# A change to a kernel

A Trainium2 kernel in raw Bass. Each change is traced through the code before it is run; then its result is given, and at the end why.

## The inputs

From the reference program:

~~~python
D_MODEL = 1024
BATCH = 1
SEQ = 256
DEPTH = 2
N_HEADS = 8
HEAD_DIM = 64
QK_WIDTH = 2 * N_HEADS * HEAD_DIM
V_WIDTH = N_HEADS * 2 * HEAD_DIM
Q_BLOCK = 128
ATTN_SCALE = HEAD_DIM ** -0.5
CONV_WIDTH = 31
D_FF = 3584
N_EXPERTS = 8
TOP_K = 2
PLE_DIM = 256
N_EVEN = (DEPTH + 1) // 2
N_ODD = DEPTH // 2
NORM_EPS = 1e-6
LN_EPS = 1e-5
kernel_name = 'hybrid_diffattn_conformer_moe_ple'
~~~

The reference program's inputs, by name, type and shape:

~~~text
x: float32 [1, 256, 1024]
p: float32 [2, 1, 256, 256]
mix_norm_g: float32 [2, 1024]
ffn_norm_g: float32 [2, 1024]
attn_w_qkv: float32 [1, 1024, 3072]
attn_w_o: float32 [1, 1024, 1024]
attn_g_q: float32 [1, 2, 64]
attn_g_k: float32 [1, 2, 64]
attn_lam_q1: float32 [1, 64]
attn_lam_k1: float32 [1, 64]
attn_lam_q2: float32 [1, 64]
attn_lam_k2: float32 [1, 64]
attn_g_sub: float32 [1, 128]
conv_w_pw1: float32 [1, 1024, 2048]
conv_b_pw1: float32 [1, 2048]
conv_w_dw: float32 [1, 31, 1024]
conv_b_dw: float32 [1, 1024]
conv_ln_g: float32 [1, 1024]
conv_ln_b: float32 [1, 1024]
conv_w_pw2: float32 [1, 1024, 1024]
conv_b_pw2: float32 [1, 1024]
ffn_w_gate: float32 [1, 1024, 3584]
ffn_w_up: float32 [1, 1024, 3584]
ffn_w_down: float32 [1, 3584, 1024]
moe_w_router: float32 [1, 1024, 8]
moe_b_router: float32 [1, 8]
moe_w_gate: float32 [1, 8, 1024, 3584]
moe_w_up: float32 [1, 8, 1024, 3584]
moe_w_down: float32 [1, 8, 3584, 1024]
ple_w_proj: float32 [2, 256, 1024]
ple_norm_g: float32 [2, 1024]
ple_gate_norm_g: float32 [2, 1024]
ple_w_gate: float32 [2, 1024, 1024]
~~~

## The kernel

This version passes the check below. Parts that the changes do not touch are left out, as marked.

~~~python
from contextlib import ExitStack
import concourse.bass as bass
from concourse import mybir
F32 = mybir.dt.float32
F32R = mybir.dt.float32r
I32 = mybir.dt.int32
ACT = mybir.ActivationFunctionType
ALU = mybir.AluOpType
AX = mybir.AxisListType.X
P = 128
CW = 512
UNIT = 2 * CW
# ... lines 13 to 18 left out
def program(nc, x, p, mix_norm_g, ffn_norm_g, attn_w_qkv, attn_w_o, attn_g_q, attn_g_k,
# ... lines 20 to 24 left out
    _, S, D = x.shape
    T = S // P
    KT = D // P
    FF = ffn_w_gate.shape[2]
    STEPS = FF // CW
    NE = moe_w_router.shape[2]
# ... lines 31 to 35 left out
    LIGHT = P // 2
    HW = CW // 2
    GW = 2 * CW
    GROUPS = 4
    EXTRA = P // 4
# ... lines 41 to 47 stand in the diff
    assert FF == 3 * GW + CW and (T, KT, STEPS, NE, H, NQKV, NO) == (2, 8, 7, 8, 8, 6, 2) and 3 * STEPS * 2 % RING == 0
    EPS, LN_EPS = 1e-6, 1e-5
# ... lines 50 to 53 left out
    JOB = 3 * STEPS * 4
# ... lines 55 to 59 left out
    U_MOE = U_PROJ1 + 2
# ... lines 61 to 65 left out
    with ExitStack() as ctx:
# ... lines 67 to 77 left out
        xres = sb("residual", [P, T, D])
# ... lines 79 to 84 left out
        jpos = sb("job_positions", [P, T, NCOL])
        jgate = sb("job_gates", [P, T, NCOL])
        jtab = sb("job_table", [1, NCOL + 2], I32)
# ... lines 88 to 91 left out
        xel, sgl, hTl, selTl = overlay(
            ("extra_act", [P, KT, EXTRA], F32), ("extra_silu", [P, HW], F32), ("extra_hidden_T", [P, 2, P], F32),
            ("extra_one_hot_T", [P, S], F32))
# ... lines 95 to 106 left out
        sg, hid, hThi, hTlo, ysb, sel, selg, selT = overlay(
            ("silu_gate", [P, T, CW], F32), ("hidden", [P, T, CW], F32),
            ("hidden_T_hi", [P, T, CW], F32R), ("hidden_T_lo", [P, T, CW], F32R),
            ("expert_out", [P, D], F32), ("one_hot", [P, T, P], F32),
            ("one_hot_gated", [P, T, P], F32), ("one_hot_gated_T", [P, S], F32))
# ... lines 112 to 121 left out
        sg_row, hid_row, hThi_row, hTlo_row = row_of(sg), row_of(hid), row_of(hThi), row_of(hTlo)
# ... lines 123 to 140 left out
        ps = ctx.enter_context(nc.psum_tensor("psum", [P, 8, CW], F32))
# ... lines 142 to 144 left out
        extra_pos = small[:, 146:148]
# ... lines 146 to 158 left out
        lo_done = sem("lo_done")
        unit_used = sem("unit_used")
# ... lines 161 to 247 left out
        big_lo_done = sem("big_lo_done")
# ... lines 249 to 253 left out
        lsilu_done = sem("extra_silu_done")
        lh_done = sem("extra_hidden_done")
        lhT_ready = sem("extra_hidden_T_ready")
        lhT_done = sem("extra_hidden_T_done")
        yl_done = sem("extra_y_done")
        gsilu_done = sem("group_silu_done")
        gh_done = sem("group_hidden_done")
        ghT_ready = sem("group_hidden_T_ready")
        ghThi_done = sem("group_hidden_T_hi_done")
        ghTlo_done = sem("group_hidden_T_lo_done")
        xe_done = sem("gather_done")
        selg_done = sem("one_hot_gated_done")
# ... lines 266 to 268 left out
        selT_done = sem("one_hot_T_done")
        y_done = sem("y_done")
        sc_ready = sem("scatter_ready")
        sc_done = sem("scatter_added")
        scl_ready = sem("extra_scatter_ready")
        scl_done = sem("extra_scatter_added")
# ... lines 275 to 286 left out
        def after(n, per, j):
# ... lines 288 to 304 stand in the diff
            def to(self, n):
                while self.next < n:
                    self.one(self.next, self.j)
                    self.next += 1
# ... lines 309 to 317 left out
            def step(self, ins):
                self.wait(self.add(ins))
# ... lines 320 to 329 left out
        def _(sp):
# ... lines 331 to 378 left out
            def expert(first, wg, wu, wd, j=None):
                for s in range(3):
                    wide(first + GATE[s] // 2, wg, s, j)
                    if s:
                        rows(first + DOWN[s - 1] // 2, wd, s - 1, j)
                    wide(first + UP[s] // 2, wu, s, j)
                columns(first + GATE[3] // 2, wg, STEPS - 1, j)
# ... lines 386 to 400 stand in the diff
            columns(U_QKV // 2, wqkv, 0)
# ... lines 402 to 407 left out
            sp.wait_ge(consts_in, 16 * N_CONSTS)
# ... lines 409 to 422 left out
            sp.wait_ge(tab_done, 1)
            _, last = job_counts(sp)
            def weights_of(column):
# ... lines 426 to 436 stand in the diff
            sp.wait_ge(rows_ready, after(2, 2, last))
            sp.dma_start(xn[:, :, :], kept.rearrange("p (t n) -> p t n", t=T)).then_inc(emb1_in, 16)
            for c in range(NO):
                columns((U_GATE1 + 4 * c) // 2, ple_w_gate[1], c, last)
            for c in range(NO):
                for t in range(T):
                    sp.wait_ge(out_ready, T * c + t + 1)
# ... lines 444 to 447 left out
        def _(pool):
# ... lines 449 to 452 left out
            pool.affine_select(out=ident[:, :], in_=ident[:, :], compare_op=ALU.not_equal, fill=1.0,
                               base=0, pattern=[[-1, P]], channel_multiplier=1).then_inc(masks_done, 1)
            pool.affine_select(out=mask[:, :], in_=mask[:, :], compare_op=ALU.is_ge, fill=NEG,
                               base=0, pattern=[[-1, P]], channel_multiplier=1).then_inc(masks_done, 1)
            pool.affine_select(out=upper[:, :], in_=ones[:, :], compare_op=ALU.is_gt, fill=0.0,
                               base=0, pattern=[[1, P]], channel_multiplier=-1).then_inc(masks_done, 1)
# ... lines 459 to 480 left out
        def _(pe):
# ... lines 482 to 788 left out
            def gather_rows(slots, bank):
# ... lines 790 to 801 left out
            def gather_transpose(slots, bank, n, j):
                for half in range(1 if slots == LIGHT else 2):
                    pe.wait_ge(rows_done, after(n + (2 if slots == LIGHT else half + 1), 2, j))
                    for k in range(4):
                        last = pe.transpose(ps[:, bank + half, k * P:(k + 1) * P],
                                            rows_g[:, half, k * P:(k + 1) * P], ident[:, :])
                    last.then_inc(xe_ready, 2 if slots == LIGHT else 1)
# ... lines 809 to 815 left out
            def select_transpose(j, bank=6):
                pe.wait_ge(selg_done, j + 1)
# ... lines 818 to 820 left out
            def next_rows(j, slots, bank=6):
                pe.wait_ge(selT_done, j + 1)
                pe.wait_ge(sel_done, j + 2)
                gather_rows(slots, bank)
# ... lines 825 to 836 stand in the diff
                               after(16 * (u // 2 // RING + 1), 16 * (JOB // 2 // RING), unit_job))
                def wide_unit(u, lhs, bank, first, last):
# ... lines 839 to 842 left out
                    ins.then_inc(lo_done, 1)
                def narrow_unit(u, i, bank):
# ... lines 845 to 850 left out
                    ins.then_inc(lo_done, 1)
                def light_linear(unit, s, bank, middle=None):
                    for i in range(UNITS[s]):
                        if s < 3:
                            wide_unit(first + unit + i, xe[:, i, :], bank, i == 0, i == KT - 1)
                        else:
                            narrow_unit(first + unit + i, i, bank)
# ... lines 858 to 866 stand in the diff
                def light_transpose(s):
                    pe.wait_ge(gh_done, step(s + 1))
                    for f in range(UNITS[s] // 2):
                        last = pe.transpose(ps[:, 2, f * P:(f + 1) * P], hid_row[:, row_tile(f, s)], ident[:, :])
                    last.then_inc(ghT_ready, 1)
                def light_down(s):
                    pe.wait_ge(ghThi_done, step(s + 1))
                    per = UNITS[s] // 2
                    for kt in range(UNITS[s]):
                        wide_unit(first + DOWN[s] + kt, hTf[:, kt % per, halves[kt // per]], 3,
# ... lines 877 to 883 stand in the diff
                        pe.wait_ge(selT_done, done + 1)
                    light_linear(GATE[s], s, 0, s - 1 if s else None)
                    if s == 0:
                        pe.wait_ge(sc_done, 4 * done + 4)
# ... lines 888 to 907 left out
            def small_job(j):
                def step(n):
                    return after(GROUPS + n, GROUPS, j)
# ... lines 911 to 941 left out
                for s in range(GROUPS):
# ... lines 943 to 950 left out
                    if s == 3:
                        pe.wait_ge(ghTlo_done, step(3))
                    small_linear(UP[s], s, 2)
# ... lines 954 to 963 stand in the diff
                    for half in range(2):
                        cols = slice(half * CW, (half + 1) * CW)
                        ins = three(ps[:, banks + half, :], hi, lo, whi[:, s, cols], wlo[:, s, cols], first, last)
                    ins.then_inc(unit_used, 1)
                def narrow_unit(unit, i, bank):
                    pe.wait_ge(big_lo_done, unit + 1)
# ... lines 970 to 975 left out
                def extra_linear(unit, s, i, at):
# ... lines 977 to 987 left out
                    ins.then_inc(lo_done, 1)
                def extra_down(unit, s, kt):
                    pe.wait_ge(big_lo_done, unit + 1)
                    w = raw(U_MOE + unit)
                    per = UNITS[s] // NQ
# ... lines 993 to 999 stand in the diff
                        if i == extras_at:
                            behind(UNITS[s] - 1)
                            for k in range(UNITS[s]):
                                extra(k)
                        main(i)
                        if extras_at is None:
                            behind(i)
                    if extras_at is None:
                        for i in range(UNITS[s]):
                            extra(i)
                def linear_section(unit, s, banks, at, behind):
                    def main(i):
                        if s < 3:
                            wide_unit(unit + i, xehi[:, i, :], xelo[:, i, :], banks, i == 0, i == KT - 1)
                        else:
# ... lines 1015 to 1040 stand in the diff
                            for t in range(T):
                                for q in range(NQ):
# ... lines 1043 to 1045 left out
                        if s == 0 and i == 2:
                            pe.wait_ge(extra_rows_done, 1)
                            for k in range(2):
                                ins = pe.transpose(ps[:, 7, k * P:(k + 1) * P], rows_x[:, k * P:(k + 1) * P], ident[:, :])
# ... lines 1050 to 1060 stand in the diff
                            ins.then_inc(selT_ready, 1)
# ... lines 1062 to 1117 stand in the diff
            gate(U_GATE1, 7, last, lambda c: None, 0, last=True)
        @block.scalar
        def _(act):
# ... lines 1121 to 1363 left out
            hi_half(20, 1, vec(V_FFN + KT))
# ... lines 1365 to 1375 stand in the diff
                    act.wait_ge(rows_ready, after(n + 2, 2, j))
                    act.activation(rows_g[:, 0, :], ps[:, bank, :], ACT.Copy).then_inc(rows_done, 2)
                else:
                    for half in range(2):
                        act.wait_ge(rows_ready, after(n + half + 1, 2, j))
                        act.activation(rows_g[:, half, :], ps[:, bank + half, :], ACT.Copy).then_inc(rows_done, 1)
            def gather_light(n, j, bank=7, last_alone=False):
                act.wait_ge(xe_ready, after(n + 2, 2, j))
                act.activation(xe.rearrange("p (h k) n -> p k h n", h=2),
                               ps[:, bank, :].rearrange("p (k h n) -> p k h n", k=4, h=2),
                               ACT.Copy).then_inc(xe_done, 1 if last_alone else 2)
            rows_copy(LIGHT, 2, 0, None)
            gather_light(0, None, 2)
            act.wait_ge(lo_done, U_PROJ1 + 2)
# ... lines 1390 to 1400 stand in the diff
                    act.activation(hTf[:, 0:n, :], ps[:, 2, 0:n * P].rearrange("p (f n) -> p f n", f=n),
                                   ACT.Copy).then_inc(ghThi_done, 1)
                act.sem_inc(hi_done, JOB)
                for s in range(GROUPS):
# ... lines 1405 to 1410 left out
                    if s == 1:
                        act.wait_ge(selT_ready, done + 1)
                        act.activation(selT[:, :], ps[:, 2 if last_job else 6, 0:S], ACT.Copy).then_inc(selT_done, 1)
# ... lines 1414 to 1416 left out
                if not (last_job or between):
                    gather_hi(2, j)
# ... lines 1419 to 1425 stand in the diff
                if not last_job:
                    split.to(split.next + 2)
            def small_job(j):
                def step(n):
                    return after(GROUPS + n, GROUPS, j)
                def small_hi(s):
                    act.wait_ge(ghT_ready, step(s + 1))
                    n = UNITS[s] // 4
                    act.activation(hThi[:, 0:n, :], ps[:, 2:2 + n, :], ACT.Copy).then_inc(ghThi_done, 1)
# ... lines 1435 to 1453 left out
                split.to(U_MOE + JOB)
                act.wait_ge(unit_used, after(U_MOE + JOB, JOB, j))
# ... lines 1456 to 1476 stand in the diff
                        act.wait_ge(extra_rows_ready, 1)
# ... lines 1478 to 1483 left out
                    if s == 2:
                        split.to(u + 8)
# ... lines 1486 to 1526 stand in the diff
            split.to(U_GATE1 + 3)
# ... lines 1528 to 1538 left out
        def _(dve):
# ... lines 1540 to 1693 left out
                def hidden(n):
                    dve.wait_ge(silu_done, after(n, STEPS, job))
                    if n > 1:
                        dve.wait_ge(hT_ready, after(n - 1, STEPS, job))
                    if j is not None:
                        ins = dve.tensor_tensor(hid[:, :, :], sg[:, :, :], ps[:, 2:4, :], ALU.mult)
                    else:
                        for t in range(T):
                            ins = dve.scalar_tensor_tensor(hid[:, t, :], ps[:, 2 + t, :], rstd[:, t:t + 1],
                                                           sg[:, t, :], ALU.mult, ALU.mult)
                    ins.then_inc(h_done, 1)
                def hidden_lo(n):
                    dve.wait_ge(hThi_done, after(n, STEPS, job))
                    dve.tensor_tensor(hTlo[:, :, :], ps[:, 2:4, :], hThi[:, :, :].bitcast(F32),
                                      ALU.subtract).then_inc(hTlo_done, 1)
# ... lines 1709 to 1908 left out
            def one_hot_gated(col, slots):
                for t in range(T):
                    lanes = iota[:, 0:slots].unsqueeze(1).broadcast_to([P, P // slots, slots])
                    ins = dve.tensor_scalar(selg[:, t, :].rearrange("p (o n) -> p o n", n=slots), lanes,
                                            jpos[:, t, col], jgate[:, t, col], ALU.is_equal, ALU.mult)
                ins.then_inc(selg_done, 1)
# ... lines 1915 to 1920 left out
            count, key, top8, cap, first64 = (piece(8 * i, NE) for i in range(5))
            size, key16, rank, exist, column, expert16 = (piece(48 + 16 * i, NENT) for i in range(6))
            off16, heavy, late, alone = (piece(160 + 16 * i, NENT) for i in range(4))
            few = piece(224, 8)
            keymax, entries, over, pairs, need = (few[:, i:i + 1] for i in range(5))
            trow = piece(232, NCOL + 2)
# ... lines 1927 to 1930 left out
            iota_e, iota16 = iota[:, 0:NE], iota[:, 0:NENT]
# ... lines 1932 to 1947 left out
            own.step(dve.tensor_scalar(heavy, size, LIGHT + 0.5, None, ALU.is_gt))
            larger = piece(512, NENT * NENT).rearrange("p (e o) -> p e o", o=NENT)
# ... lines 1950 to 1971 stand in the diff
                    dve.tensor_scalar(pos16[t][:, cols], pos8[:, t, :], FAR, None, ALU.add)
# ... lines 1973 to 1984 left out
                n = own.add(dve.tensor_tensor(grid(1 + i), hot, by_entry(v), ALU.mult))
# ... lines 1986 to 1992 stand in the diff
            n = own.add(dve.tensor_scalar(jpos[:, :, 1:NCOL], jpos[:, :, 1:NCOL], -FAR, None, ALU.add))
            own.step(dve.tensor_copy(jtab[0:1, :], trow[0:1, :]))
# ... lines 1995 to 2005 stand in the diff
            dve.sem_inc(gh_done, GROUPS)
            dve.sem_inc(ghTlo_done, GROUPS)
            def next_one_hot(j, col):
                dve.wait_ge(xe_ready, 2 * j + 2)
                one_hot(col)
            def scatter_add(j, banks):
                for k in range(4):
                    half, t = (k % 2, k // 2) if banks[0] in (1, 4) else (k // 2, k % 2)
# ... lines 2014 to 2024 stand in the diff
                    dve.wait_ge(gsilu_done, step(s + 1))
                    dve.wait_ge(lo_done, after(first + UP[s] + UNITS[s], JOB, unit_job))
                    dve.wait_ge(ghT_ready, step(s))
                    dve.tensor_tensor(hid_row[:, 0:cols], sg_row[:, 0:cols], ps[:, 1, 0:cols],
                                      ALU.mult).then_inc(gh_done, 1)
# ... lines 2030 to 2035 left out
            def small_job(j):
                def step(n):
                    return after(GROUPS + n, GROUPS, j)
# ... lines 2039 to 2064 left out
            def split_big(u, j):
                dve.wait_ge(hi_done, U_MOE + JOB * j + u + 1)
# ... lines 2067 to 2127 stand in the diff
                own.wait(n)
            light_job(0, first_following, 0)
# ... lines 2130 to 2157 stand in the diff
            for half in range(2):
                dve.wait_ge(sc_ready, 4 * last + (2 * half + 2))
# ... lines 2160 to 2194 left out
~~~

## The check

Each version is built for the chip and then run in the instruction-level simulator with its race detector on. The run must end, and the outputs must be finite and agree with the reference within bounds. A version can fail by a data race, a semaphore race, a deadlock, NaN or inf, wrong values, a read of memory that it has not written, or a refusal by the build. The simulator fills memory that was never written with NaN and refuses most reads of bytes that still belong to an earlier tile. The race detector takes semaphore waits and drains, with what follows from them, as order. Queue order serves between TensorE's matmuls and transposes, except in the row-tile case below; on another engine it does not order a compute instruction's write after an earlier compute instruction's read, whatever the distance. It also counts as data races, when nothing orders them, two engines on one PSUM bank and 32-partition quadrant, reads included; two matmuls from different row tiles of one tiling mode into one bank and quadrant; and two Pool instructions in which different Q7 cores both read or both write the same 16 partitions, the cores being counted from each operand's start partition. A wait on an engine's compute instruction covers its earlier compute instructions. Most reads of SBUF or PSUM bytes last written under another tensor's name are refused, padding included.

## Change 1, to the kernel above

~~~diff
--- before.py
+++ after.py
@@ -41,7 +41,7 @@
     QW = HW // 2
     NQ = 4
     BIG = P + EXTRA
-    MAXPAIRS = 6
+    MAXPAIRS = 5
     NCOL = 16
     NENT = 2 * NE
     LAM0 = 0.2
@@ -288,17 +288,19 @@
             return n if j is None else j * per + n
         def job_counts(eng):
             return (eng.snap(eng.value_load(jtab[0:1, NCOL:NCOL + 1], min_val=1, max_val=MAXPAIRS)),
-                    eng.snap(eng.value_load(jtab[0:1, NCOL + 1:NCOL + 2], min_val=5, max_val=3 + 2 * MAXPAIRS)))
+                    eng.snap(eng.value_load(jtab[0:1, NCOL + 1:NCOL + 2], min_val=7, max_val=5 + 2 * MAXPAIRS)))
         GATE = [0, 16, 40, 64]
         UP = [8, 32, 56, 68]
         DOWN = [24, 48, 72, 80]
         UNITS = [8, 8, 8, 4]
         LAST_T = 5
-        BGATE = [0, 16, 48, 64]
-        BUP = [8, 24, 56, 68]
-        BDOWN = [32, 40, 72, 80]
-        HALF = BGATE[2]
-        BETWEEN = GROUPS + 2
+        PARTS = [[0], [1, 3], [2]]
+        PLACE = [0, 1, 3, 2]
+        BGATE = [0, 24, 60, 40]
+        BUP = [8, 32, 68, 44]
+        BDOWN = [16, 48, 76, 56]
+        STARTS = [0, 24, 60]
+        BETWEEN = [None, GROUPS + 1, GROUPS + 1 + GROUPS + 2]
         class Splitter:
             def __init__(self, one):
                 self.next, self.one, self.j = 0, one, None
@@ -386,15 +388,15 @@
                 columns(first + UP[3] // 2, wu, STEPS - 1, j)
                 rows(first + DOWN[2] // 2, wd, 2, j)
                 rows(first + DOWN[3] // 2, wd, 3, j)
-            def big_half(h, wg, wu, wd):
+            def big_part(h, wg, wu, wd):
                 first, j = U_MOE // 2, 1 + h
-                for s in (2 * h, 2 * h + 1):
+                for s in PARTS[h]:
                     for at, w in ((BGATE[s], wg), (BUP[s], wu)):
                         if s < 3:
                             wide(first + at // 2, w, s, j)
                         else:
                             columns(first + at // 2, w, STEPS - 1, j)
-                for s in (2 * h, 2 * h + 1):
+                for s in PARTS[h]:
                     rows(first + BDOWN[s] // 2, wd, s, j)
             for t in range(T):
                 sp.dma_start(xres[:, t, :], x[0, t * P:(t + 1) * P, :]).then_inc(x_in, 16)
@@ -426,11 +428,13 @@
                 e = sp.snap(sp.value_load(jtab[0:1, column], min_val=0, max_val=NE - 1))
                 return [w[0, bass.ds(e, 1), :, :].rearrange("a k n -> (a k) n")
                         for w in (moe_w_gate, moe_w_up, moe_w_down)]
-            big = weights_of(slice(1, 2))
-            big_half(0, *big)
-            expert((U_MOE + HALF) // 2, *weights_of(slice(2, 3)), 1)
-            big_half(1, *big)
-            with sp.Fori(3, last) as j:
+            big = weights_of(slice(2, 3))
+            big_part(0, *big)
+            expert((U_MOE + STARTS[1]) // 2, *weights_of(slice(1, 2)), 1)
+            big_part(1, *big)
+            expert((U_MOE + STARTS[2]) // 2, *weights_of(slice(3, 4)), 2)
+            big_part(2, *big)
+            with sp.Fori(4, last) as j:
                 expert(U_MOE // 2, *weights_of(bass.ds(j, 1)), j)
             expert(U_MOE // 2, *weights_of(bass.ds(last, 1)), last)
             sp.wait_ge(emb1_saved, 16)
@@ -825,12 +829,12 @@
             def full_scatter(half, t):
                 pe.matmul(ps[:, 2 + 2 * half + t, :], selT[:, t * P:(t + 1) * P],
                           ysb[:, half * CW:(half + 1) * CW], start=True, stop=True).then_inc(sc_ready, 1)
-            def light_job(j, last_job=False, pair=None, between=False, embedding=False):
-                first = U_MOE + (HALF if between else 0)
-                unit_job, done = (1, 1) if between else (j, j)
+            def light_job(j, last_job=False, pair=None, between=0, embedding=False):
+                first = U_MOE + (STARTS[between] if between else 0)
+                unit_job, done = (between, between) if between else (j, j)
                 halves = [slice(half * LIGHT, (half + 1) * LIGHT) for half in range(2)]
                 def step(n):
-                    return GROUPS + BETWEEN + n if between else after(GROUPS + n, GROUPS, j)
+                    return GROUPS + BETWEEN[between] + n if between else after(GROUPS + n, GROUPS, j)
                 def wait_raw(u):
                     slot = (u // 2) % RING
                     pe.wait_ge(piece_in[slot],
@@ -858,9 +862,8 @@
                         if i == 1 and middle is not None:
                             light_transpose(middle)
                         if s == 0 and unit == GATE[0] and i == 3 and pair is not None:
-                            pe.wait_ge(scl_done, 4)
                             for half in range(2):
-                                pe.wait_ge(y_done, 4 * pair + (half + 5))
+                                pe.wait_ge(y_done, 4 * pair + (half + 9))
                                 for t in range(T):
                                     full_scatter(half, t)
                             pe.sem_inc(unit_used, JOB)
@@ -877,7 +880,7 @@
                                   s == 0 and kt == 0, s == 3 and kt == UNITS[3] - 1)
                 if pair is None:
                     pe.sem_inc(unit_used, JOB)
-                pe.wait_ge(xe_done, j + 2)
+                pe.wait_ge(xe_done, between + 3 if between else j + 2)
                 for s in range(GROUPS):
                     pe.wait_ge(gsilu_done, step(s))
                     if s == 2 and (last_job or between):
@@ -954,10 +957,9 @@
                 next_rows(j, LIGHT)
                 small_down(2)
                 small_down(3)
-            def big_half(h):
+            def big_part(h):
                 quarters = [slice(q * EXTRA, (q + 1) * EXTRA) for q in range(NQ)]
                 seen = GROUPS * (1 + h)
-                one, two = 2 * h, 2 * h + 1
                 def wide_unit(unit, hi, lo, banks, first, last):
                     pe.wait_ge(big_lo_done, unit + 1)
                     s = (U_MOE + unit) % SPLIT
@@ -993,7 +995,7 @@
                     for q in range(NQ):
                         ins = pe.matmul(ps[quarters[q], 7, 0:HW], hTl[:, kt % per, quarters[kt // per]],
                                         w[:, q * HW:(q + 1) * HW],
-                                        start=s == 0 and kt == 0, stop=s == 3 and kt == UNITS[3] - 1)
+                                        start=PLACE[s] == 0 and kt == 0, stop=PLACE[s] == 3 and kt == UNITS[s] - 1)
                     ins.then_inc(lo_done, 1)
                 def section(s, main, extra, behind, extras_at=None):
                     for i in range(UNITS[s]):
@@ -1015,26 +1017,26 @@
                             narrow_unit(unit + i, i, banks)
                     section(s, main, lambda i: extra_linear(unit + i, s, i, at), behind)
                 def hidden_T(s):
-                    pe.wait_ge(gh_done, GROUPS + seen + s + 1)
+                    pe.wait_ge(gh_done, GROUPS + seen + PLACE[s] + 1)
                     for f in range(UNITS[s]):
                         last = pe.transpose(ps[:, 2 + f // 4, f % 4 * P:(f % 4 + 1) * P],
                                             hid_row[:, row_tile(f, s)], ident[:, :])
                     last.then_inc(ghT_ready, 1)
                 def extra_hidden_T(s):
-                    pe.wait_ge(lh_done, s + 1)
+                    pe.wait_ge(lh_done, PLACE[s] + 1)
                     for f in range(UNITS[s] // NQ):
                         last = pe.transpose(ps[:, 6, f * P:(f + 1) * P], hidl[:, row_tile(f, s)], ident[:, :])
                     last.then_inc(lhT_ready, 1)
                 def down_section(s):
-                    pe.wait_ge(ghTlo_done, GROUPS + seen + s + 1)
+                    pe.wait_ge(ghTlo_done, GROUPS + seen + PLACE[s] + 1)
                     def main(kt):
                         rows = slice(kt * P, (kt + 1) * P)
                         wide_unit(BDOWN[s] + kt, hThi_row[:, rows], hTlo_row[:, rows], 4,
-                                  s == 0 and kt == 0, s == 3 and kt == UNITS[3] - 1)
+                                  PLACE[s] == 0 and kt == 0, PLACE[s] == 3 and kt == UNITS[s] - 1)
                     def behind(i):
                         if i == UNITS[s] - 1:
-                            pe.wait_ge(lhT_done, s + 1)
-                    section(s, main, lambda kt: extra_down(BDOWN[s] + kt, s, kt), behind, 2 if s == 3 else None)
+                            pe.wait_ge(lhT_done, PLACE[s] + 1)
+                    section(s, main, lambda kt: extra_down(BDOWN[s] + kt, s, kt), behind, UNITS[s] - 2 if PLACE[s] == 3 else None)
                 def in_gate(s):
                     def behind(i):
                         if s == 0 and i == 0:
@@ -1050,11 +1052,10 @@
                             ins.then_inc(xel_ready, 1)
                         if s == 0 and i == UNITS[s] - 1:
                             pe.wait_ge(xel_done, 1)
-                        if s == 0 and i == 3:
-                            pe.wait_ge(sc_done, 8)
+                        if s == PARTS[h][0] and i == 3:
+                            pe.wait_ge(sc_done, 4 * h + 8)
                         if s == 2 and i == 3:
-                            pe.wait_ge(sc_done, 12)
-                            pe.wait_ge(selg_done, 3)
+                            pe.wait_ge(selg_done, 4)
                             pe.wait_ge(selgl_done, 1)
                             for t in range(T):
                                 ins = pe.transpose(ps[:, 2, t * P:(t + 1) * P], selg[:, t, :], ident[:, :])
@@ -1062,56 +1063,68 @@
                             for t in range(T):
                                 ins = pe.transpose(ps[:, 3, t * P:(t + 1) * P], selgl[:, t, :], ident[:, :])
                             ins.then_inc(selTl_ready, 1)
-                        if s == two:
-                            if i == (3 if s < 3 else 0):
-                                hidden_T(one)
-                            if i == (4 if s < 3 else 1):
-                                extra_hidden_T(one)
+                        if s != PARTS[h][0]:
+                            if i == 0:
+                                hidden_T(PARTS[h][0])
+                            if i == 1:
+                                extra_hidden_T(PARTS[h][0])
                             if i == UNITS[s] - 1:
-                                pe.wait_ge(lhT_done, s)
+                                pe.wait_ge(lhT_done, PLACE[s])
                     return behind
                 def in_up(s):
                     def behind(i):
                         if i == UNITS[s] - 1:
-                            pe.wait_ge(lsilu_done, s + 1)
+                            pe.wait_ge(lsilu_done, PLACE[s] + 1)
                     return behind
                 if h == 0:
                     pe.wait_ge(xelo_done, 2)
                 else:
-                    pe.wait_ge(sc_done, 9)
-                for s in (one, two):
-                    pe.wait_ge(gsilu_done, GROUPS + seen + s)
+                    pe.wait_ge(sc_done, 4 * h + 5)
+                for s in PARTS[h]:
+                    pe.wait_ge(gsilu_done, GROUPS + seen + PLACE[s])
                     linear_section(BGATE[s], s, 0, 0, in_gate(s))
                     if s == 2:
-                        pe.wait_ge(selT_done, 3)
+                        pe.wait_ge(selT_done, 4)
                         pe.wait_ge(selTl_done, 1)
-                    if s == two:
-                        pe.wait_ge(ghTlo_done, GROUPS + seen + s)
+                    pe.wait_ge(ghTlo_done, GROUPS + seen + PLACE[s])
                     linear_section(BUP[s], s, 2, HW, in_up(s))
+                following = P if h == 2 else LIGHT
                 pe.wait_ge(sel_done, 3 + h)
-                gather_rows(LIGHT, 1)
-                down_section(one)
-                hidden_T(two)
-                extra_hidden_T(two)
-                gather_transpose(LIGHT, 0, 2, 1 + h)
-                down_section(two)
-            def big_extra_scatter():
+                if following == P:
+                    pe.wait_ge(gsilu_done, GROUPS + seen + GROUPS)
+                gather_rows(following, 0 if following == P else 1)
+                for s in PARTS[h][:-1]:
+                    down_section(s)
+                hidden_T(PARTS[h][-1])
+                extra_hidden_T(PARTS[h][-1])
+                gather_transpose(following, 0, 2, 1 + h)
+                down_section(PARTS[h][-1])
+            def big_scatter():
                 pe.wait_ge(yl_done, 1)
-                pe.wait_ge(y_done, 6)
-                for half in range(2):
-                    for t in range(T):
-                        pe.matmul(ps[:, 2 + 2 * half + t, :], selTl[:, t * P:(t + 1) * P],
-                                  hid_row[:, half * CW:(half + 1) * CW], start=True, stop=True).then_inc(scl_ready, 1)
+                for k in range(4):
+                    half, t = k // 2, k % 2
+                    pe.matmul(ps[:, (2, 3, 6, 7)[k], :], selTl[:, t * P:(t + 1) * P],
+                              hid_row[:, half * CW:(half + 1) * CW], start=True, stop=True).then_inc(scl_ready, 1)
+                pe.wait_ge(y_done, 8)
+                for k in range(4):
+                    half, t = k // 2, k % 2
+                    if k > 1:
+                        pe.wait_ge(scl_done, k - 1)
+                    pe.matmul(ps[:, (4, 5, 2, 3)[k], :], selT[:, t * P:(t + 1) * P],
+                              ysb[:, half * CW:(half + 1) * CW], start=True, stop=True).then_inc(sc_ready, 1)
             light_job(0, embedding=True)
-            big_half(0)
-            light_job(2, between=True)
-            big_half(1)
-            big_extra_scatter()
+            big_part(0)
+            light_job(None, between=1)
+            big_part(1)
+            light_job(None, between=2)
+            big_part(2)
+            big_scatter()
             pe.wait_ge(tab_done, 1)
             pairs, last = job_counts(pe)
             with pe.Fori(0, pairs) as i:
-                light_job(2 * i + 3, pair=i)
                 small_job(2 * i + 4)
+                light_job(2 * i + 5, pair=i)
+            small_job(2 * pairs + 4)
             light_job(last, last_job=True, pair=pairs)
             for half in range(2):
                 x_transpose(5, half, 0)
@@ -1365,11 +1378,11 @@
             root(4)
             act.wait_ge(r_step, 1)
             act.activation(small[:, 140:142], small[:, 138:140], ACT.Exp).then_inc(r_step, 1)
-            def gather_hi(n, j):
+            def gather_hi(n, j, bank=6):
                 for b in range(2):
                     act.wait_ge(xe_ready, after(n + b + 1, 2, j))
                     act.activation(xehi[:, 4 * b:4 * b + 4, :],
-                                   ps[:, 6 + b, :].rearrange("p (k n) -> p k n", k=4),
+                                   ps[:, bank + b, :].rearrange("p (k n) -> p k n", k=4),
                                    ACT.Copy).then_inc(xehi_done, 1)
             def rows_copy(slots, bank, n, j):
                 if slots == LIGHT:
@@ -1390,11 +1403,11 @@
             embed_root(4, emb1)
             act.sem_inc(gsilu_done, GROUPS)
             act.sem_inc(ghThi_done, GROUPS)
-            def light_job(j, last_job=False, between=False, embedding=False):
-                first = U_MOE + (HALF if between else 0)
-                unit_job, done = (1, 1) if between else (j, j)
+            def light_job(j, last_job=False, between=0, embedding=False):
+                first = U_MOE + (STARTS[between] if between else 0)
+                unit_job, done = (between, between) if between else (j, j)
                 def step(n):
-                    return GROUPS + BETWEEN + n if between else after(GROUPS + n, GROUPS, j)
+                    return GROUPS + BETWEEN[between] + n if between else after(GROUPS + n, GROUPS, j)
                 def hidden_T(s):
                     act.wait_ge(ghT_ready, step(s + 1))
                     n = UNITS[s] // 2
@@ -1419,7 +1432,7 @@
                 if embedding:
                     act.wait_ge(emb1_saved, 16)
                 if not last_job:
-                    split.j, split.next = (2, U_MOE + HALF) if between else (j + 1, U_MOE)
+                    split.j, split.next = (between + 1, U_MOE + STARTS[between]) if between else (j + 1, U_MOE)
                     split.to(split.next + 2)
                 act.wait_ge(lo_done, after(first + JOB, JOB, unit_job))
                 act.activation(ysb[:, 0:CW], ps[:, 3, :], ACT.Copy).then_inc(y_done, 2)
@@ -1456,21 +1469,21 @@
                 for half in range(2):
                     act.activation(ysb[:, half * CW:(half + 1) * CW], ps[:, 4 + half, :],
                                    ACT.Copy).then_inc(y_done, 1)
-            def big_half(h):
+            def big_part(h):
                 base = U_MOE + JOB * (1 + h)
                 seen = GROUPS * (1 + h)
-                one, two = 2 * h, 2 * h + 1
-                split.j, split.next = 1 + h, U_MOE + BGATE[one] + 4
+                final = PARTS[h][-1]
+                split.j, split.next = 1 + h, U_MOE + STARTS[h] + 4
                 def small_hi(s):
-                    act.wait_ge(ghT_ready, GROUPS + seen + s + 1)
+                    act.wait_ge(ghT_ready, GROUPS + seen + PLACE[s] + 1)
                     n = UNITS[s] // 4
                     act.activation(hThi[:, 0:n, :], ps[:, 2:2 + n, :], ACT.Copy).then_inc(ghThi_done, 1)
                 def extra_T(s):
-                    act.wait_ge(lhT_ready, s + 1)
+                    act.wait_ge(lhT_ready, PLACE[s] + 1)
                     n = UNITS[s] // NQ
                     act.activation(hTl[:, 0:n, :], ps[:, 6, 0:n * P].rearrange("p (f n) -> p f n", f=n),
                                    ACT.Copy).then_inc(lhT_done, 1)
-                for s in (one, two):
+                for s in PARTS[h]:
                     u, n = U_MOE + BGATE[s], UNITS[s]
                     if s == 0:
                         split.to(u + 5)
@@ -1486,41 +1499,52 @@
                         act.wait_ge(selTl_ready, 1)
                         act.activation(selT[:, :], ps[:, 2, 0:S], ACT.Copy).then_inc(selT_done, 1)
                         act.activation(selTl[:, :], ps[:, 3, 0:S], ACT.Copy).then_inc(selTl_done, 1)
-                    if s == two:
-                        split.to(u + (7 if s < 3 else 4))
-                        small_hi(one)
-                        extra_T(one)
+                    if s != PARTS[h][0]:
+                        split.to(u + 4)
+                        small_hi(PARTS[h][0])
+                        extra_T(PARTS[h][0])
                     split.to(u + n + 3)
                     act.wait_ge(unit_used, base + BGATE[s] + n)
-                    act.wait_ge(gh_done, GROUPS + seen + s)
+                    act.wait_ge(gh_done, GROUPS + seen + PLACE[s])
                     act.activation(sg[:, 0:n // 4, :], ps[:, 0:n // 4, :], ACT.Silu).then_inc(gsilu_done, 1)
                     split.to(u + n + 4)
                     act.wait_ge(lo_done, base + BGATE[s] + n)
-                    if s:
-                        act.wait_ge(lh_done, s)
+                    if PLACE[s]:
+                        act.wait_ge(lh_done, PLACE[s])
                     cols = n // 4 * QW
                     act.activation(sgl[:, 0:cols], ps[:, 6, 0:cols], ACT.Silu).then_inc(lsilu_done, 1)
-                split.to(U_MOE + BDOWN[one] + 3)
-                rows_copy(LIGHT, 1, 2, 1 + h)
-                split.to(U_MOE + BDOWN[two] + 4)
-                small_hi(two)
-                extra_T(two)
-                gather_light(2, 1 + h, 0, last_alone=h == 1)
-                split.to(U_MOE + BDOWN[two] + UNITS[two])
-                act.wait_ge(big_lo_done, BDOWN[two] + UNITS[two])
+                split.to(U_MOE + BDOWN[PARTS[h][0]] + 3)
+                if h < 2:
+                    rows_copy(LIGHT, 1, 2, 1 + h)
+                else:
+                    rows_copy(P, 0, 2, 1 + h)
+                split.to(U_MOE + BDOWN[final] + 4)
+                small_hi(final)
+                extra_T(final)
+                if h < 2:
+                    gather_light(2, 1 + h, 0, last_alone=h == 1)
+                else:
+                    gather_hi(2, 1 + h, 0)
+                split.to(U_MOE + BDOWN[final] + UNITS[final])
+                act.wait_ge(big_lo_done, BDOWN[final] + UNITS[final])
             light_job(0, embedding=True)
-            big_half(0)
-            light_job(2, between=True)
-            big_half(1)
-            act.wait_ge(unit_used, U_MOE + 3 * JOB)
+            big_part(0)
+            light_job(None, between=1)
+            big_part(1)
+            light_job(None, between=2)
+            big_part(2)
+            act.wait_ge(unit_used, U_MOE + 4 * JOB)
             for half in range(2):
                 act.activation(ysb[:, half * CW:(half + 1) * CW], ps[:, 4 + half, :],
                                ACT.Copy).then_inc(y_done, 1)
+            split.j, split.next = 4, U_MOE
+            split.to(U_MOE + 4)
             act.wait_ge(tab_done, 1)
             pairs, last = job_counts(act)
             with act.Fori(0, pairs) as i:
-                light_job(2 * i + 3)
                 small_job(2 * i + 4)
+                light_job(2 * i + 5)
+            small_job(2 * pairs + 4)
             split.j = last
             light_job(last, last_job=True)
             split.next = U_GATE1
@@ -1950,22 +1974,22 @@
             n = own.add(dve.tensor_tensor(larger, key16.unsqueeze(1).broadcast_to([P, NENT, NENT]),
                                           key16.unsqueeze(2).broadcast_to([P, NENT, NENT]), ALU.is_gt))
             dve.reduce_sum(over, heavy, AX)
-            dve.tensor_scalar(alone, iota16, -2.0, -2.0, ALU.mult, ALU.add)
+            dve.tensor_scalar(alone, iota16, -2.0, -4.0, ALU.mult, ALU.add)
             own.step(dve.reduce_sum(entries, exist, AX))
             own.step(dve.tensor_scalar(alone, alone, entries, 0.5, ALU.add, ALU.is_gt))
             own.step(dve.reduce_sum(need, alone, AX))
+            own.step(dve.tensor_scalar(over, over, -1.0, None, ALU.add))
             own.step(dve.tensor_scalar(pairs, over, need, 1.0, ALU.max, ALU.max))
             own.wait(n)
             own.step(dve.reduce_sum(rank, larger, AX))
-            dve.tensor_scalar(late, rank, pairs, None, ALU.is_ge)
+            dve.tensor_scalar(late, rank, pairs, 0.5, ALU.subtract, ALU.is_gt)
             dve.tensor_scalar(column, rank, 2.0, 5.0, ALU.mult, ALU.add)
             own.step(dve.tensor_scalar(alone, rank, pairs, 2.0, ALU.subtract, ALU.mult))
-            own.step(dve.tensor_scalar(alone, alone, 2.0, 3.0, ALU.add, ALU.max))
             own.step(dve.tensor_tensor(alone, alone, column, ALU.subtract))
             own.step(dve.tensor_tensor(alone, alone, late, ALU.mult))
             own.step(dve.tensor_tensor(column, column, alone, ALU.add))
             own.step(dve.tensor_tensor(column, column, exist, ALU.mult))
-            own.step(dve.scalar_tensor_tensor(column[:, 0:NE], top8, 2.0, column[:, 0:NE], ALU.mult, ALU.add))
+            own.step(dve.scalar_tensor_tensor(column[:, 0:NE], top8, 3.0, column[:, 0:NE], ALU.mult, ALU.add))
             for t in range(T):
                 for part in range(2):
                     cols = slice(part * NE, (part + 1) * NE)
@@ -1986,7 +2010,7 @@
             own.wait(n)
             dve.memset(trow[:, 0:1], 0.0)
             dve.tensor_copy(trow[:, NCOL:NCOL + 1], pairs)
-            dve.tensor_scalar(trow[:, NCOL + 1:NCOL + 2], pairs, 2.0, 3.0, ALU.mult, ALU.add)
+            dve.tensor_scalar(trow[:, NCOL + 1:NCOL + 2], pairs, 2.0, 5.0, ALU.mult, ALU.add)
             for i, (_, dst) in enumerate(rows_of):
                 n = own.add(dve.reduce_sum(dst, grid(1 + i), AX))
             own.wait(n)
@@ -1995,11 +2019,11 @@
             dve.sem_inc(tab_done, 1)
             own.wait(n)
             embed_norm(1, 4, emb1)
-            def gather_lo(seen):
+            def gather_lo(seen, bank=6):
                 for b in range(2):
                     dve.wait_ge(xehi_done, seen + (b + 1))
                     dve.tensor_tensor(xelo[:, 4 * b:4 * b + 4, :],
-                                      ps[:, 6 + b, :].rearrange("p (k n) -> p k n", k=4),
+                                      ps[:, bank + b, :].rearrange("p (k n) -> p k n", k=4),
                                       xehi[:, 4 * b:4 * b + 4, :].bitcast(F32),
                                       ALU.subtract).then_inc(xelo_done, 1)
             dve.sem_inc(sc_done, 4)
@@ -2014,11 +2038,11 @@
                     dve.wait_ge(sc_ready, 4 * j + k + 1)
                     cols = xres[:, t, half * CW:(half + 1) * CW]
                     dve.tensor_tensor(cols, cols, ps[:, banks[k], :], ALU.add).then_inc(sc_done, 1)
-            def light_job(j, following, gathered=None, last_job=False, between=False):
-                first = U_MOE + (HALF if between else 0)
-                unit_job = 1 if between else j
+            def light_job(j, following, gathered=None, last_job=False, between=0):
+                first = U_MOE + (STARTS[between] if between else 0)
+                unit_job = between if between else j
                 def step(n):
-                    return GROUPS + BETWEEN + n if between else after(GROUPS + n, GROUPS, j)
+                    return GROUPS + BETWEEN[between] + n if between else after(GROUPS + n, GROUPS, j)
                 dve.sem_inc(ghTlo_done, GROUPS)
                 for s in range(GROUPS):
                     cols = UNITS[s] * HW // 4
@@ -2067,61 +2091,76 @@
                 dve.tensor_tensor(wlo[:, (U_MOE + u) % SPLIT, :], raw(U_MOE + u),
                                   whi[:, (U_MOE + u) % SPLIT, :].bitcast(F32), ALU.subtract).then_inc(big_lo_done, 1)
             units = Splitter(split_big)
-            def big_half(h):
+            def big_part(h):
                 base = U_MOE + JOB * (1 + h)
                 seen = GROUPS * (1 + h)
-                one, two = 2 * h, 2 * h + 1
+                final = PARTS[h][-1]
                 def hidden(s):
                     n = UNITS[s] // 4
                     dve.wait_ge(unit_used, base + BUP[s] + UNITS[s])
-                    dve.wait_ge(gsilu_done, GROUPS + seen + s + 1)
-                    dve.wait_ge(ghT_ready, GROUPS + seen + s)
+                    dve.wait_ge(gsilu_done, GROUPS + seen + PLACE[s] + 1)
+                    dve.wait_ge(ghT_ready, GROUPS + seen + PLACE[s])
                     dve.tensor_tensor(hid[:, 0:n, :], sg[:, 0:n, :], ps[:, 2:2 + n, :], ALU.mult).then_inc(gh_done, 1)
                     cols = UNITS[s] // 4 * QW
                     dve.wait_ge(lo_done, base + BUP[s] + UNITS[s])
-                    dve.wait_ge(lsilu_done, s + 1)
-                    if s:
-                        dve.wait_ge(lhT_ready, s)
+                    dve.wait_ge(lsilu_done, PLACE[s] + 1)
+                    if PLACE[s]:
+                        dve.wait_ge(lhT_ready, PLACE[s])
                     dve.tensor_tensor(hidl[:, 0:cols], sgl[:, 0:cols], ps[:, 6, HW:HW + cols],
                                       ALU.mult).then_inc(lh_done, 1)
                 def hidden_lo(s):
                     n = UNITS[s] // 4
-                    dve.wait_ge(ghThi_done, GROUPS + seen + s + 1)
+                    dve.wait_ge(ghThi_done, GROUPS + seen + PLACE[s] + 1)
                     dve.tensor_tensor(hTlo[:, 0:n, :], ps[:, 2:2 + n, :], hThi[:, 0:n, :].bitcast(F32),
                                       ALU.subtract).then_inc(ghTlo_done, 1)
-                units.to(BGATE[two] + 3)
-                hidden(one)
-                units.to(BGATE[two] + (7 if h == 0 else 4))
-                hidden_lo(one)
-                next_one_hot(1 + h, slice(2 + h, 3 + h))
-                units.to(BUP[two] + UNITS[two] + 3)
-                hidden(two)
-                units.to(BDOWN[two] + 4)
-                hidden_lo(two)
-                units.to(BDOWN[two] + UNITS[two])
+                if len(PARTS[h]) > 1:
+                    units.to(BGATE[final] + 3)
+                    hidden(PARTS[h][0])
+                    units.to(BGATE[final] + 4)
+                    hidden_lo(PARTS[h][0])
+                else:
+                    units.to(BUP[final] + 2)
+                next_one_hot(1 + h, slice((1, 3, 4)[h], (1, 3, 4)[h] + 1))
+                units.to(BUP[final] + UNITS[final] + 3)
+                hidden(final)
+                units.to(BDOWN[final] + 4)
+                hidden_lo(final)
+                if h == 2:
+                    gather_lo(2, 0)
+                units.to(BDOWN[final] + UNITS[final])
+                dve.wait_ge(unit_used, base + BDOWN[final] + 1)
             def big_gates():
-                one_hot_gated(slice(1, 2), P)
+                one_hot_gated(slice(2, 3), P)
                 for t in range(T):
                     lanes = iota[:, 0:EXTRA].unsqueeze(1).broadcast_to([P, NQ, EXTRA])
                     ins = dve.tensor_scalar(selgl[:, t, :].rearrange("p (o n) -> p o n", n=EXTRA), lanes,
-                                            extra_pos[:, t:t + 1], jgate[:, t, 1:2], ALU.is_equal, ALU.mult)
+                                            extra_pos[:, t:t + 1], jgate[:, t, 2:3], ALU.is_equal, ALU.mult)
                 ins.then_inc(selgl_done, 1)
-            def big_extra_scatter():
+            def big_scatter():
                 dve.wait_ge(lhT_ready, 4)
+                dve.wait_ge(ghT_ready, GROUPS + GROUPS * 3 + GROUPS)
                 own.step(dve.memset(hid_row[:, :], 0.0))
-                dve.wait_ge(lo_done, U_MOE + 3 * JOB)
+                dve.wait_ge(lo_done, U_MOE + 4 * JOB)
                 for q in range(NQ):
                     rows = slice(q * EXTRA, (q + 1) * EXTRA)
                     ins = dve.tensor_copy(hid_row[rows, q * HW:(q + 1) * HW], ps[rows, 7, 0:HW])
                 ins.then_inc(yl_done, 1)
+                split.j, split.next = 4, U_MOE
+                split.to(U_MOE + 2)
                 for k in range(4):
                     half, t = k // 2, k % 2
                     dve.wait_ge(scl_ready, k + 1)
                     cols = xres[:, t, half * CW:(half + 1) * CW]
-                    dve.tensor_tensor(cols, cols, ps[:, 2 + k, :], ALU.add).then_inc(scl_done, 1)
+                    dve.tensor_tensor(cols, cols, ps[:, (2, 3, 6, 7)[k], :], ALU.add).then_inc(scl_done, 1)
+                for k in range(4):
+                    half, t = k // 2, k % 2
+                    dve.wait_ge(sc_ready, 12 + k + 1)
+                    cols = xres[:, t, half * CW:(half + 1) * CW]
+                    dve.tensor_tensor(cols, cols, ps[:, (4, 5, 2, 3)[k], :], ALU.add).then_inc(sc_done, 1)
+                split.to(U_MOE + 4)
             def first_following():
-                next_one_hot(0, slice(1, 2))
-                own.step(dve.tensor_scalar(extra_pos, jpos[:, :, 1], -float(P), None, ALU.add))
+                next_one_hot(0, slice(2, 3))
+                own.step(dve.tensor_scalar(extra_pos, jpos[:, :, 2], -float(P), None, ALU.add))
                 for t in range(T):
                     n = own.add(dve.tensor_scalar(sell[:, t, :], iota[:, 0:EXTRA], extra_pos[:, t:t + 1], None,
                                                   ALU.is_equal))
@@ -2130,28 +2169,31 @@
             units.j = 1
             units.to(4)
             scatter_add(0, (4, 5, 3, 2))
-            big_half(0)
-            one_hot_gated(slice(2, 3), LIGHT)
-            light_job(2, lambda: None, between=True)
-            units.j = 2
-            units.to(HALF + 2)
-            scatter_add(1, (1, 2, 3, 6))
-            units.to(HALF + 4)
-            big_gates()
-            big_half(1)
-            big_extra_scatter()
+            big_part(0)
+            for between in (1, 2):
+                one_hot_gated(slice(2 * between - 1, 2 * between), LIGHT)
+                light_job(None, lambda: None, between=between)
+                units.j = between + 1
+                units.to(STARTS[between] + 2)
+                scatter_add(between, (1, 2, 3, 6))
+                units.to(STARTS[between] + 4)
+                if between == 2:
+                    big_gates()
+                big_part(between)
+            big_scatter()
             pairs, last = job_counts(dve)
             with dve.Fori(0, pairs) as i:
-                j = 2 * i + 3
-                one_hot_gated(bass.ds(j, 1), LIGHT)
-                scatter_add(2 * i + 2, (2, 3, 4, 5))
-                light_job(j, lambda: next_one_hot(j, bass.ds(j + 1, 1)), 2 * i + 2)
-                split.j, split.next = 2 * i + 4, U_MOE
+                j = 2 * i + 4
+                small_job(j)
+                one_hot_gated(bass.ds(j + 1, 1), LIGHT)
+                scatter_add(j, (2, 3, 4, 5))
+                light_job(j + 1, lambda: next_one_hot(j + 1, bass.ds(j + 2, 1)), j)
+                split.j, split.next = j + 2, U_MOE
                 split.to(U_MOE + 2)
-                scatter_add(j, (4, 5, 3, 2))
+                scatter_add(j + 1, (4, 5, 3, 2))
                 split.to(U_MOE + 4)
-                small_job(2 * i + 4)
-            scatter_add(2 * pairs + 2, (2, 3, 4, 5))
+            small_job(2 * pairs + 4)
+            scatter_add(2 * pairs + 4, (2, 3, 4, 5))
             split.j = last
             one_hot_gated(bass.ds(last, 1), LIGHT)
             light_job(last, lambda: None, last_job=True)
~~~

### Trace

1. Hunks in order.
- Constants: MAXPAIRS 5; `last` in 7..15; PARTS, PLACE, BGATE, BUP, BDOWN, STARTS, BETWEEN.
- SP: the big expert's weights in three parts, from table column 2; lights from columns 1 and 3.
- PE: `light_job` takes between=1 or 2; `big_part`; `big_scatter` on banks 2, 3, 6, 7 then 4, 5, 2, 3; the loop runs small then light, with one small after it.
- ACT: `gather_hi` gets a bank; `big_part`; a pre-split for job 4.
- DVE: the column formula, `gather_lo` bank, `big_part`, `big_scatter`, the loop order.

2. Do the units tile? Part 0 takes 0-7, 8-15, 16-23. Part 1 takes gate1 24-31, up1 32-39, gate3 40-43, up3 44-47, down1 48-55, down3 56-59. Part 2 takes 60-67, 68-75, 76-83. JOB is 3\*7\*4 = 84. The light between=1 starts at JOB+24 and ends at 2\*JOB+24, where part 1 (base 2\*JOB) begins. Between=2 runs from 2\*JOB+60 to 3\*JOB+60, and part 2 ends at 4\*JOB. SP issues the same order, so ring counts stay contiguous.

3. Are the table columns right? `top8` times 3 replaces times 2 as the big column moves from 1 to 2, so a value is index plus one and zero means absent. Ranks 0..p are not late (`rank - pairs > 0.5` fails): values 2r+5, indices 4, 6, ..., 2p+4, the small jobs. For late rank p+k the value is 2k: indices 1, 3, 5, ..., 2p+5. Those are exactly the lights. Capacity is (p+1)+(p+3) = 2p+4, and `need` counts i with entries-4-2i > 0.5, which matches. Heavy entries need p+1 small slots, and `over` is decremented. At p=5 the last index is 15, under NCOL 16, with capacity 14 as before. The new in-place step on `over` follows own.step waits after its reduction.

4. Group counters. gsilu_done starts at 4, and light 0 gives 8. Part 0 waits 4+4+0 = 8 and leaves 9. Between 1: 4+5+n = 9+n, leaving 13. Part 1: 4+8+PLACE[1] = 13, then 14, leaving 15. Between 2: 4+11 = 15, leaving 19. Part 2: 4+12+3 = 19, leaving 20. Small job 4 has step(0) = 20. The same numbers hold for gh_done, ghT_ready and ghTlo_done, whose light contribution is the DVE sem_inc of 4. The now unconditional `ghTlo_done` wait sees 8, 13, 14, 19.

5. Gather counters. xe_ready is 2 for job 0 and 4 after light 0; next_one_hot waits 4, 6, 8 in the three parts, and PE waits sel_done 3, 4, 5. xe_done: 2, then +2 = 4 (between=1 waits 4), then last_alone +1 = 5 (between=2 waits 5), then small 4 adds 2 = 7, and light 5 waits 7. rows_done for h=2 is 9 and 10. The final SP wait 2\*last+2 matches.

6. Does part 2's full gather on banks 0 and 1 race? Gate 2's result there is read by ACT's Silu; `pe.wait_ge(gsilu_done, GROUPS + seen + GROUPS)` asks 20, which is that Silu. Row copies precede the transposes through rows_done. gather_hi waits xe_ready 9 and 10; gather_lo waits xehi_done 3 and 4, the first big gather having given 2. xehi is overwritten only after PE's linears, earlier than those transposes. In the loop `gathered` = 4 for light 5, which is the new running count.

7. Part 1 slots, a possible deadlock. ACT splits to 44 before small_hi(1), which needs units up to about 39 used if SPLIT is 4 (its line is left out); up1 reaches 40 freely. DVE stops at 43, then does hidden(1). PE does unit 40, then hidden_T(1). DVE goes to 44, then hidden_lo(1). Unit 43's behind waits lhT_done 2, which ACT gives before splitting further. Then up3 waits ghTlo 14. No cycle. Part 0: DVE reaches 10, writes sel, reaches 19, hidden(0), then 20; ACT splits 19, copies rows, reaches 20. That closes too.

8. Do scatters still holding banks 1, 2, 3 and 6 meet the next part? PE waits sc_done 4h+5 (9, 13) before bank 1, and 4h+8 (8, 12, 16) at unit 3. Extras touch bank 6 only after all mains of the section. selg_done and selT_done are 4 for the big job, after lights 0, 1 and 2.

9. big_scatter. Bank 7's partial is copied by DVE before yl_done; bank 6 was read by extra_T (lhT_done 4); banks 2 and 3 by hidden_lo. hid_row is zeroed after ghT_ready 20 and lhT_ready 4. Second set: banks 4 and 5 after y_done 8 (2+2+2+2); bank 2 after scl_done 1; bank 3 after scl_done 2. sc_ready goes 13..16. Small 4 then scatters at 17..20, y_done 9 and 10, matching 4\*pair+half+9. sc_done before small 4 is 4+16 = 20, and light 5 waits 24. The removed scl_done wait is implied by DVE order: the scl adds precede the sc adds. Which sc_done values the small job waits for lies in left-out lines, but the total entering small 4 is unchanged.

10. Is the splitters' job index right in the loop? ACT and DVE set `split.j = 4` before the loop, and the body now opens with small_job(2\*i+4). Formerly light_job (ACT) and an explicit assignment (DVE) set it just before. If small_job does not set split.j itself, the second pass waits on stale counts, and the small job after the loop uses an expression of i. The lines that would show `split.j = j` (1435-1453, 2039-2064) are left out, so this stays open. Split.next is U_MOE+4 at both entries, consistent with both closing sites.

11. Loop bounds: the light's one-hot index is 2i+6 with i at most 4, giving 14; the final small reaches 15 at most. Both fit 16 columns. hi_done totals U_MOE+4\*JOB before job 4, three lights at JOB plus 84, as split.j=4 requires.

12. Weighing. Every printed count, bank and column agrees. The riskiest new access is the full-width gather into banks 0 and 1 in part 2, closed by the gsilu_done wait for 20. What remains is the unseen handling of split.j in small_job, whose failure would be a data race or a hang. The forecast is a pass with moderate confidence.

Verdict before the run: it passes the check (chance of passing: 66 in 100).

### Result

The version failed with a semaphore race.

~~~text
SemaphoreRace: PE (I-5946) increments semaphore 116:unit_used from 380 to 464 and is not ordered after DVE (I-12785)'s wait for it >= 377, which can be met by PE (I-5903) (incremented it to 377) and also by this update: on hardware the wait may pass after either.
~~~

## Trying a fix

The 380 to 464 step is `pe.sem_inc(unit_used, JOB)` opening light job between=2: part 1 ends at unit 60, and 84 follows. The wait for 377 is the line that the change adds to DVE's `big_part`: it is base + 56 + 1 with h=1, met by the first matmul unit of `down_section(3)`. A `sem_inc` does not wait for earlier matmuls, and PE waits on nothing there that follows 377: with four slots, likely, splitting the last unit asks only for 376. Parts 0 and 2 end in eight units, so they are covered. The wait evidently serves to keep the light's `dve.sem_inc(ghTlo_done, GROUPS)` behind `hidden_lo(final)`, whose increment PE counts. The repair must keep that order. Waiting on `ghTlo_done` itself does so in every part; delaying PE's increment could starve the weight ring.

~~~diff
--- before.py
+++ after.py
@@ -2129,5 +2129,5 @@
                     gather_lo(2, 0)
                 units.to(BDOWN[final] + UNITS[final])
-                dve.wait_ge(unit_used, base + BDOWN[final] + 1)
+                dve.wait_ge(ghTlo_done, GROUPS + seen + PLACE[final] + 1)
             def big_gates():
                 one_hot_gated(slice(2, 3), P)
~~~

DVE now waits for 9, 15 and 20 on `ghTlo_done`, each reached by its own `hidden_lo(final)`, so no new cycle can form. The light's `sem_inc` then follows the increments that PE's wait counted, and the uncovered wait on `unit_used` is gone. The risk is that the old wait also guarded a buffer in left-out lines, or that a later race was hidden, for instance in `small_job` after the loop was turned round. Chance of passing: 77 in 100.

The patched version failed with a data race.

~~~text
RaceCondition: Single-core race (core 0)
READ(residual) without proper synchronization with prior op WRITE(residual) which is DVE instruction #656, but this READ is only synchronized with DVE instructions through #653.
Prior Instruction I-12896 : DVE TensorTensor wait:S[extra_scatter_ready]>=1 out=[dt.float32@residual_set:[[2048, 128], [1, 512]]] in=[dt.float32@residual_set:[[2048, 128], [1, 512]], dt.float32@psum_set+1024:[[4096, 128], [1, 512]]] op=AluOpType.add  update:S[extra_scatter_added]++1
Current Instruction I-12904 : DVE TensorTensor wait:S[scatter_ready]>=13 out=[dt.float32@residual_set:[[2048, 128], [1, 512]]] in=[dt.float32@residual_set:[[2048, 128], [1, 512]], dt.float32@psum_set+2048:[[4096, 128], [1, 512]]] op=AluOpType.add  update:S[scatter_added]++1
~~~

### A second try, on top of the first

The semaphore race is gone, so that cause held; a second fault, which it hid, now shows. The message names two DVE adds in `big_scatter`: I-12896, the first add of the `scl_ready` loop, writes a block of `residual`, and I-12904, the first add of the `sc_ready` loop, reads it while ordered only through DVE instruction 653, not 656. Both loops walk `half, t = k // 2, k % 2`, so each block is summed twice on one engine, and queue order does not make such a read safe. `sc_ready` 13 comes from a matmul that waits for `y_done` only; the `scl_done` waits of 1 and 2 before the third and fourth matmuls leave the third and fourth adds uncovered too. The new back-to-back loops set it off. One DVE wait for `scl_done` 4 between them covers all blocks.

~~~diff
--- before.py
+++ after.py
@@ -2153,4 +2153,5 @@
                     cols = xres[:, t, half * CW:(half + 1) * CW]
                     dve.tensor_tensor(cols, cols, ps[:, (2, 3, 6, 7)[k], :], ALU.add).then_inc(scl_done, 1)
+                dve.wait_ge(scl_done, 4)
                 for k in range(4):
                     half, t = k // 2, k % 2
~~~

All four increments of `scl_done` come from earlier DVE adds, whose matmuls wait for nothing in the second loop, so the wait ends and no later increment can race with it. It orders all four repeated blocks. What remains is the small job 4 after it: its left-out waits must order banks 2 to 5 and the next adds to `residual` after `sc_done` 20, and `small_job` must set its own splitter index. Chance of passing: 74 in 100.

The patched version passed the check.

The pass confirms both patches together; the run of the first patch no longer reported the semaphore race. The patched version was not run on a chip. Both patches cure their faults. The matmul that raises `sc_ready` to 13 also follows PE's wait for `yl_done` 1, so `y_done` is not its only wait. The single wait for `scl_done` 4 is stricter than each block needs: the first `sc_ready` add may no longer overlap the last `scl_ready` adds. That the removed wait served `ghTlo_done` stays unproven, as no run left the wait out. The count of four slots was a guess at a left-out line.

## Why change 1 failed

For a wait for at least a count, an uncounted increment is safe when ordered after the wait, or after the increments counted; here the 380 to 464 step was neither. Before the change no such wait stood there, and light job 3's `pe.wait_ge(scl_done, 4)` parted the two sets of adds.

The PSUM page of the Trainium skill says a semaphore op waits only for earlier dispatch, so on a chip the bulk increment could land early; harm is unclear.

The trace in hindsight. No step visited `dve.wait_ge(unit_used, base + BDOWN[final] + 1)`. Step 4 counted the group semaphores and left `unit_used` out, and step 12 wrongly took the handling of `split.j` in `small_job` for all that remained. The order against `pe.sem_inc(unit_used, JOB)` was never asked. The `hidden` waits on `unit_used` come before the jump because PE later waits on `gh_done`; in part 1 the new wait is followed by no DVE increment that PE needs before it.

Step 9's "implied by DVE order" holds for later PE work, since a wait on a DVE instruction covers its earlier ones. It is false for the residual tile: the removed wait had also ordered the two sets of adds, and queue order on DVE does not. PE's `pe.wait_ge(scl_done, k - 1)` serves the reuse of banks 2 and 3, and orders no add after its own partner; the patched version's wait does. The Vector page of the Trainium skill reports that one intervening DVE op removed stale reads; three stand here, so a chip may not show this fault.

To carry over. When a change adds a wait for at least a count, check that each increment that the wait does not count is ordered after the wait, or after the increments that it counts; a `sem_inc` is not ordered after the completion of its own engine's earlier compute instructions unless a wait or a drain covers them. For repeated read-modify-writes of one SBUF region on DVE, find the semaphore wait or drain that orders each pair.
